# A change to a kernel

A Trainium2 kernel in raw Bass. Each change is traced through the code before it is run; then its result is given, and at the end why.

## The inputs

From the reference program:

~~~python
D_MODEL = 1024
BATCH = 1
SEQ = 256
DEPTH = 1
CHUNK = 64
P_DIM = 256
SB_HEAD_DIM = 64
SB_WIDTH = 3 * D_MODEL // 8
SB_HEADS = SB_WIDTH // SB_HEAD_DIM
SB_QBLOCK = 128
ML_HEADS = 4
ML_WIDTH = 3 * D_MODEL // 8
ML_HEAD_DIM = ML_WIDTH // ML_HEADS
CONV_K = 4
SGU_WIDTH = D_MODEL - SB_WIDTH - ML_WIDTH
SGU_GROUPS = 4
SGU_GROUP_DIM = SGU_WIDTH // SGU_GROUPS
SGU_BLOCK = 128
IN_SPLITS = (SB_WIDTH, SB_WIDTH, SB_WIDTH, ML_WIDTH, ML_WIDTH, ML_WIDTH, ML_WIDTH, ML_HEADS, ML_HEADS, SGU_WIDTH, SGU_WIDTH)
N_IN = 3 * SB_WIDTH + 4 * ML_WIDTH + 2 * ML_HEADS + 2 * SGU_WIDTH
N_GROUPS = 4
EXPERTS_PER_GROUP = 8
N_EXPERTS = N_GROUPS * EXPERTS_PER_GROUP
TOP_K = 2
D_EXPERT = D_MODEL // 4
MOE_BLOCK = 512
EPS = 1e-6
F32 = jnp.float32
CONV_WIDTH = D_MODEL
CONV_TAPS = 31
DIFF_HEADS = 8
DIFF_HEAD_DIM = 64
DIFF_V_DIM = 2 * DIFF_HEAD_DIM
QK_WIDTH = DIFF_HEADS * 2 * DIFF_HEAD_DIM
ATTN_WIDTH = DIFF_HEADS * DIFF_V_DIM
ROPE_THETA = 500000.0
Q_BLOCK = 128
TOP_K_2 = 8
def setup_inputs(seed=0):
    out = dict(first_inputs(seed))
    for name, value in second_inputs(seed + 1).items():
        if name != "x":
            out[name + "_2"] = value
    return out
def setup_inputs(seed=0):
    import zlib
    import numpy as np
    out = dict(_drawn_inputs(seed))
    spreads = {}
    factors = {'conv_b': 3.664,
     'igate_b': 46.644,
     'sgu_ln_b': 3.869,
     'router_gb': 3.415,
     'router_eb': 2.961,
     'ple_norm_g': 2.904,
     'norm1_g_2': 2.667,
     'conv_dw_b_2': 4.176,
     'conv_ln_g_2': 3.118,
     'conv_ln_b_2': 7.364,
     'b_pw2_2': 5.397,
     'q_norm_g_2': 4.268,
     'k_norm_g_2': 5.502,
     'lambda_q1_2': 124.96,
     'lambda_k1_2': 124.312,
     'lambda_q2_2': 7.469,
     'lambda_k2_2': 4.346,
     'subln_g_2': 2.757}
    for name, (base, spread) in spreads.items():
        noise = np.random.default_rng([zlib.crc32(name.encode()), seed]).standard_normal(out[name].shape)
        drawn = base * np.exp(spread * noise) if base else spread * noise
        out[name] = __import__('jax').numpy.asarray(drawn.astype(out[name].dtype))
    for name, factor in factors.items():
        out[name] = (out[name] * factor).astype(out[name].dtype)
    return out
~~~

## The kernel

This version passes the check below. Parts that the changes do not touch are left out, as marked.

~~~python
import contextlib
import math
import numpy as np
import concourse.bass as bass
from concourse import mybir
F32 = mybir.dt.float32
I32 = mybir.dt.int32
BF16 = mybir.dt.bfloat16
F32R = mybir.dt.float32r
ALU = mybir.AluOpType
ACT = mybir.ActivationFunctionType
AX = mybir.AxisListType
P = 128
T = 256
TT = T // P
D = 1024
KC = D // P
EPS = 1e-6
RING = 6
SLOT = KC * 512
SBW, SBH, SBD = 384, 6, 64
MLW, MLH, MLD = 384, 4, 96
SGW, SGG, SGD = 256, 4, 64
CONV_K = 4
TAPS = 31
AH, AD = 8, 64
ROT = 8
THETA = 500000.0
LAMBDA0 = 0.2
ROUTED_SCALE = 2.5
TWO_PI = 2 * math.pi
R_N1, R_YG, R_PLE, R_SGB, R_C = 0, 8, 16, 24, 28
N_ROWS = 36
OFF = 1024
JOB = 32
PER = 4
JOBS = 84
PINNED = 2 * PER
GU_SLOTS, DOWN_SLOTS = 7, 4
ACC, BG, BT, BD = 0, 4, 5, 6
ROUND_INT = float(2 ** 23)
FIRST, APART = 1000000, 20000
class Moe:
    pass
def rounds(eng, m, ev, body):
    body(0)
    with eng.Fori(1, m.FIXED) as it:
        body(it)
    eng.wait_ge(ev(m.p + "list"), 1)
    n = all_rounds(eng, m)
    with eng.Fori(0, (m.most - m.FIXED) // 8) as c:
        with eng.If(n > c * 8 + m.FIXED):
            with eng.Fori(0, 8) as k:
                g = c * 8 + k + m.FIXED
                with eng.If(n > g):
                    body(g)
def all_rounds(eng, m):
    return eng.value_load(m.lst[0:1, m.L_ALL:m.L_ALL + 1], min_val=m.FIXED, max_val=m.most)
def wait_if(eng, sem, value):
    if not isinstance(value, int) or value > 0:
        eng.wait_ge(sem, value)
def moe_sp_first(sp, m, ev, first, last):
    for e in range(first, last):
        slot = m.gu_slot(e)
        if m.before[slot]:
            sp.wait_ge(ev(m.before[slot][0]), m.before[slot][1])
        m.load_gu(sp, slot, e, ev(f"w_in{slot}"))
def moe_sp(sp, m, ev):
    def down(slot, e, sem):
        sp.dma_start(m.dring[:, slot, :], m.w_down[bass.ds(e, 1)].rearrange("o (p k) n -> p (o k n)", p=P)).then_inc(sem, 16)
    def expert(at):
        if at < PINNED:
            return at
        return sp.value_load(m.lst[0:1, m.L_X + at:m.L_X + at + 1], min_val=0, max_val=m.E - 1)
    def load_gu(at):
        slot, e = m.gu_slot(at), expert(at)
        m.load_gu(sp, slot, e, ev(f"w_in{slot}"))
    def load_down(at):
        down(at % DOWN_SLOTS, expert(at), ev(f"w_in_d{at % DOWN_SLOTS}"))
    sp.wait_ge(ev(m.p + "tok3"), 3 * TT)
    sp.wait_ge(ev(m.over[0]), m.over[1])
    sp.wait_ge(ev(m.p + "oneh"), 1)
    for at in range(PER):
        load_down(at)
    load_gu(RING)
    for i in range(1, m.NQ):
        e = expert(PER * i + 3)
        sp.wait_ge(ev(m.p + "gu"), m.begin[i])
        m.load_gu(sp, m.gu_slot(PER * i + 3), e, ev(f"w_in{m.gu_slot(PER * i + 3)}"))
        e = expert(PER * i)
        sp.wait_ge(ev(m.p + "down"), 2 * m.begin[i])
        down(0, e, ev("w_in_d0"))
        for j in range(1, PER):
            load_down(PER * i + j)
        if i == 1:
            sp.wait_ge(ev(m.p + "order"), 1)
        if i + 1 < m.NQ:
            for j in range(PER, PER + 3):
                load_gu(PER * i + j)
    sp.wait_ge(ev(m.p + "list"), 1)
    n = all_rounds(sp, m)
    def pair(g, gu_done):
        down_done = g * 2
        both = [sp.value_load(m.lst[0:1, bass.ds(g + (2 + j) * JOBS, 1)], min_val=0, max_val=m.E - 1) for j in range(2)]
        sp.wait_ge(ev(m.p + "gu"), gu_done)
        for j in range(2):
            slot = m.gu_slot(m.E + j)
            m.load_gu(sp, slot, both[j], ev(m.p + "more_gu"))
        sp.wait_ge(ev(m.p + "down"), down_done)
        for j in range(2):
            down(j, both[j], ev(m.p + "more_down"))
    with sp.If(n > m.FIXED):
        pair(m.FIXED, m.begin[m.NQ - 1])
        with sp.Fori(0, (m.most - m.FIXED) // 8) as c:
            with sp.If(n > c * 8 + m.FIXED + 1):
                with sp.Fori(0, 8) as k:
                    g = c * 8 + k + (m.FIXED + 1)
                    with sp.If(n > g):
                        pair(g, g)
def part_out(act, m, ev, part):
    for t in range(TT):
        if part:
            act.wait_ge(ev(m.p + "rest"), 2 * part - 1 + t)
        src = m.rest[t] if part else m.tokens[:, t, :]
        act.copy(m.tok3[:, part * TT + t, :].rearrange("q (k p) -> q k p", k=KC),
                 src.rearrange("q (p k) -> q k p", k=KC)).then_inc(ev(m.p + "tok3"), 1)
def moe_pool(pool, m, ev):
    E, NQ = m.E, m.NQ
    loose = dict(allow_small_or_imprecise_dtypes=True)
    at = m.rank_at.rearrange("p (i j) -> p i j", j=PER)
    pool.iota(at[:, :, 0:2], pattern=[[2, NQ], [1, 2]], base=PINNED // 2, channel_multiplier=0, **loose)
    pool.iota(at[:, :, 2:4], pattern=[[-2, NQ], [-1, 2]], base=E - 1 + PINNED // 2, channel_multiplier=0, **loose)
    pool.iota(m.tie, pattern=[[-1, E]], base=0, channel_multiplier=0, **loose)
    pool.iota(m.tie_col, pattern=[[0, 1]], base=0, channel_multiplier=-1, **loose)
    pool.drain()
    pool.iota(m.rank_at[:, 0:PINNED], pattern=[[1, PINNED]], base=0, channel_multiplier=0, **loose)
    pool.iota(m.tie[:, 0:PINNED], pattern=[[-APART, PINNED]], base=FIRST, channel_multiplier=0, **loose)
    pool.iota(m.tie_col[0:PINNED, :], pattern=[[0, 1]], base=FIRST, channel_multiplier=-APART, **loose)
    usual = 2 if m.R.count(2) > m.R.count(1) else 1
    base2 = m.base[:, NQ:].rearrange("p (i h) -> p i h", h=2)
    under2 = m.under.rearrange("p (i h) -> p i h", h=2)
    pool.memset(m.seg[:, 0:NQ], float(usual))
    pool.memset(m.base[:, 0:NQ], -1.0)
    pool.memset(m.lim[:, 0:NQ], 1.0)
    pool.memset(m.lim[:, NQ:], 0.0)
    pool.memset(base2[:, :, 0:1], 1.0 + 2 * (usual - 1))
    pool.memset(base2[:, :, 1:2], 1.0)
    pool.memset(under2[:, :, 0:1], 1.0 - usual - 0.25 / JOB)
    pool.memset(under2[:, :, 1:2], -0.25 / JOB)
    pool.drain()
    for i in range(PINNED // PER, NQ):
        if m.R[i] != usual:
            pool.memset(m.seg[:, i:i + 1], float(m.R[i]))
            pool.memset(base2[:, i, 0:1], 1.0 + 2 * (m.R[i] - 1))
            pool.memset(under2[:, i, 0:1], 1.0 - m.R[i] - 0.25 / JOB)
    for i in range(PINNED // PER):
        pool.memset(m.seg[:, i:i + 1], float(m.R[i]))
        pool.memset(m.lim[:, i:i + 1], float(m.R[i]))
# ... lines 159 to 161 left out
    for part in range(2):
        for t in range(TT):
            pool.wait_ge(ev(m.p + "tok3"), 2 * part + t + 1)
            src = m.rest[t] if part else m.tokens[:, t, :]
            pool.tensor_tensor(m.rest[t].rearrange("q (p k) -> q p k", k=KC), src.rearrange("q (p k) -> q p k", k=KC),
                               m.tok3[:, part * TT + t, :].rearrange("q (k p) -> q p k", k=KC), ALU.subtract)
            pool.drain().then_inc(ev(m.p + "rest"), 1)
def moe_act(act, m, ev, ps):
    def rows_out(at, r):
        act.wait_ge(ev(m.p + "T"), at)
        act.copy(m.xsT[:, 4 * r:4 * r + 4, :].rearrange("p a b -> p (a b)"), ps[:, BT, :]).then_inc(ev(m.p + "Te"), 1)
    rows_out(1, 0)
    rows_out(2, 1)
    def one(g):
        wait_if(act, ev(m.p + "hid"), g)
        act.wait_ge(ev(m.p + "gu"), g + 1)
        act.activation(m.sg, ps[:, BG, 0:256], ACT.Silu).then_inc(ev(m.p + "silu"), 1)
        rows_out(g * 2 + 3, 0)
        rows_out(g * 2 + 4, 1)
        wait_if(act, ev(m.p + "split"), g)
        act.wait_ge(ev(m.p + "down"), g * 2 + 1)
        act.activation(m.ys[:, 0:512], ps[:, BD, :], ACT.Copy, scale=m.sc[:, 1:2]).then_inc(ev(m.p + "ya"), 1)
    rounds(act, m, ev, one)
def moe_dve(dve, m, ev, ps, shared=None):
    E = m.E
    def columns(experts, firsts):
        for j in range(PER):
            dve.tensor_tensor(m.oneh[:, :, JOB * j:JOB * j + JOB], firsts[j // 2].unsqueeze(1).to_broadcast([P, TT, JOB]),
                              m.pos[:, :, experts[j]].to_broadcast([P, TT, JOB]), ALU.is_equal)
            dve.tensor_copy(m.tgs[:, :, 1 + j:2 + j], m.gate[:, :, experts[j]])
        dve.drain()
        dve.tensor_copy(m.oneb, m.oneh)
        dve.drain().then_inc(ev(m.p + "oneh"), 1)
    def onehot(g):
        packed = dve.value_load(m.lst[0:1, bass.ds(g, 1)], min_val=0, max_val=2 ** 24 - 1)
        chunks = dve.value_load(m.lst[0:1, bass.ds(g + JOBS, 1)], min_val=0, max_val=255)
        columns([bass.ds((packed >> (6 * j)) & (m.E - 1), 1) for j in range(PER)],
                [m.iota[:, bass.ds(((chunks >> (4 * h)) & 15) * JOB, JOB)] for h in range(2)])
    def pinned(r):
        i = max(i for i in range(m.NQ) if m.begin[i] <= r)
        chunk = JOB * (r - m.begin[i])
        columns([slice(PER * i + j, PER * i + j + 1) for j in range(PER)], [m.iota[:, chunk:chunk + JOB]] * 2)
    def slot_columns():
        dve.tensor_copy(m.scn[:, 0:1], ps[:, BG, 256:257])
        dve.tensor_tensor_reduce(out=m.own, in0=ps[:, BG, 257:257 + PER], in1=m.group, scale=1.0, scalar=0.0, op0=ALU.mult,
                                 op1=ALU.add, accum_out=m.scn[:, 1:2])
# ... lines 208 to 217 left out
    dve.wait_ge(ev(m.p + "permp"), 1)
    dve.tensor_copy(m.order, ps[:, BD, 0:E])
    dve.drain()
    dve.tensor_copy(m.lst[0:1, m.L_X:m.L_X + E], m.order[0:1, :])
    dve.tensor_copy(m.sorted, ps[:, BD, E:2 * E])
    dve.drain().then_inc(ev(m.p + "order"), 1)
    dve.wait_ge(ev(m.p + "T"), 2)
    pinned(1)
# ... lines 226 to 228 left out
    dve.drain().then_inc(ev(m.p + "list"), 1)
    def one(g):
        dve.wait_ge(ev(m.p + "silu"), g + 1)
        dve.tensor_tensor(m.hid, m.sg, ps[:, BG, 256:512], ALU.mult).then_inc(ev(m.p + "hid"), 1)
        dve.wait_ge(ev(m.p + "hT"), g + 1)
        dve.tensor_copy(m.hidT.rearrange("p a b -> p (a b)"), ps[:, BG, 0:256])
        slot_columns()
        dve.drain().then_inc(ev(m.p + "hTe"), 1)
        wait_if(dve, ev(m.p + "comb"), g)
        dve.tensor_scalar(m.S, m.iota[:, T:2 * T], m.sc[:, 0:1], None, ALU.is_equal).then_inc(ev(m.p + "S"), 1)
        dve.wait_ge(ev(m.p + "T"), g * 2 + 4)
        onehot(g + 2)
        dve.wait_ge(ev(m.p + "down"), g * 2 + 2)
        dve.tensor_scalar(m.ys[:, 512:1024], ps[:, BD + 1, :], m.sc[:, 1:2], None, ALU.mult)
        dve.drain()
        dve.wait_ge(ev(m.p + "ya"), g + 1)
        dve.tensor_copy(m.high, m.ys)
        dve.tensor_copy(m.sc, m.scn)
        dve.drain()
        dve.tensor_tensor(m.low, m.ys, m.high.bitcast(F32), ALU.subtract)
        dve.drain().then_inc(ev(m.p + "split"), 1)
    rounds(dve, m, ev, one)
def moe_pe(pe, m, ev, ps, shared=None):
    def slots():
        for t in range(TT):
            last = pe.matmul(ps[:, BG, 256:257 + PER], m.oneh[:, t, :], m.tgs[:, t, :],
                             start=(t == 0), stop=(t == TT - 1), skip_group_check=True)
        return last
    def pick(r):
        for c in range(4):
            f = slice((4 * r + c) * P, (4 * r + c + 1) * P)
            for part in range(3):
                for t in range(TT):
                    last = pe.matmul(ps[:, BT, c * P:(c + 1) * P], m.tok3[:, part * TT + t, f], m.oneb[:, t, :],
                                     start=(part + t == 0), stop=(part == 2 and t == TT - 1))
        last.then_inc(ev(m.p + "T"), 1)
    def combine():
        for t in range(TT):
            for n in range(2):
                for part in (m.high, m.low):
                    last = pe.matmul(ps[:, ACC + 2 * t + n, :], m.S[:, t * P:(t + 1) * P],
                                     part[:, n * 512:(n + 1) * 512], start=False, stop=True,
                                     skip_group_check=True)
        last.then_inc(ev(m.p + "comb"), 1)
# ... lines 273 to 282 left out
    if shared:
        shared()
    pe.wait_ge(ev(m.p + "sc0"), 1)
    def one(g, gu, down, gu_here=(), down_here=()):
        pe.wait_ge(ev(m.p + "Te"), g * 2 + 2)
        wait_if(pe, ev(m.p + "hTe"), g)
        for name, value in gu_here:
            pe.wait_ge(ev(name), value)
        for k in range(KC):
            for j in range(PER):
                rows = slice(JOB * j, JOB * j + JOB)
                last = pe.matmul(ps[rows, BG, :], m.xsT[:, k, rows], m.gu(gu[j], k), start=(k == 0),
                                 stop=(k == KC - 1), skip_group_check=True)
        last.then_inc(ev(m.p + "gu"), 1)
        if isinstance(g, int) and g == 0:
            pe.wait_ge(ev(m.p + "jobs"), 1)
            for i in range(4):
                last = pe.transpose(ps[0:1, BD + 1, i * JOBS:(i + 1) * JOBS], m.job[0:JOBS, i:i + 1], m.ident[0:JOBS, 0:JOBS])
            last.then_inc(ev(m.p + "jobrows"), 1)
        pe.wait_ge(ev(m.p + "oneh"), g + 2)
        pick(0)
        if not isinstance(g, int) or g > 0:
            pe.wait_ge(ev(m.p + "S"), g)
            pe.wait_ge(ev(m.p + "split"), g)
            combine()
        pe.wait_ge(ev(m.p + "hid"), g + 1)
        slots()
        for k in range(2):
            last = pe.transpose(ps[:, BG, k * P:(k + 1) * P], m.hid.rearrange("q (p k) -> q k p", k=2)[:, k, :], m.ident)
        last.then_inc(ev(m.p + "hT"), 1)
        pe.wait_ge(ev(m.p + "Te"), g * 2 + 3)
        pick(1)
        pe.wait_ge(ev(m.p + "hTe"), g + 1)
        for name, value in down_here:
            pe.wait_ge(ev(name), value)
        for n in range(2):
            for k in range(2):
                for j in range(PER):
                    rows = slice(JOB * j, JOB * j + JOB)
                    last = pe.matmul(ps[rows, BD + n, :], m.hidT[:, k, rows],
                                     m.dring[:, down[j], k * D + n * 512:k * D + n * 512 + 512],
                                     start=(k == 0), stop=(k == 1), skip_group_check=True)
            last.then_inc(ev(m.p + "down"), 1)
    for i in range(m.NQ):
        ats = range(PER * i, PER * i + PER)
        gu_here = [(f"w_in{m.gu_slot(at)}", m.gu_total[m.gu_slot(at)] + m.gu_inc * (at // GU_SLOTS + 1)) for at in ats]
        down_here = [(f"w_in_d{at % DOWN_SLOTS}", m.down_total[at % DOWN_SLOTS] + 16 * (at // DOWN_SLOTS + 1)) for at in ats]
        for r in range(m.R[i]):
            which = (0, 1, 2, 3) if r == 0 or i < PINNED // PER else (0, 1, 0, 1)
            one(m.begin[i] + r, [m.gu_slot(PER * i + w) for w in which], which, () if r else gu_here, () if r else down_here)
    pe.wait_ge(ev(m.p + "list"), 1)
    total = all_rounds(pe, m)
    extra = [m.gu_slot(m.E + j) for j in range(2)]
    with pe.Fori(0, (m.most - m.FIXED) // 8) as c:
        with pe.If(total > c * 8 + m.FIXED):
            with pe.Fori(0, 8) as k:
                with pe.If(total > c * 8 + k + m.FIXED):
                    nth = c * 8 + k + 1
                    one(c * 8 + k + m.FIXED, [extra[0], extra[1]] * 2, (0, 1, 0, 1),
                        [(m.p + "more_gu", nth * (2 * m.gu_inc))], [(m.p + "more_down", nth * 32)])
    pe.wait_ge(ev(m.p + "S"), total)
    pe.wait_ge(ev(m.p + "split"), total)
    combine()
    pe.drain().then_inc(ev(m.p + "acc"), 1)
def route_lists_pe(pe, m, ev, ps):
    pe.wait_ge(ev(m.p + "mask"), 1)
    E = m.E
    b = ps[:, BG, :]
    pe.matmul(b[:, 0:E], m.before_tri, m.mask[:, 0, :], start=True, stop=True)
    pe.matmul(b[:, E:2 * E], m.ones, m.mask[:, 0, :], start=True, stop=False)
    pe.matmul(b[:, E:2 * E], m.before_tri, m.mask[:, 1, :], start=False, stop=True)
    pe.matmul(b[:, 2 * E:3 * E], m.ones, m.mask[:, 0, :], start=True, stop=False)
    pe.matmul(b[:, 2 * E:3 * E], m.ones, m.mask[:, 1, :], start=False, stop=True)
    for t in range(TT):
        last = pe.matmul(ps[0:E, BT, 0:1], m.mask[:, t, :], m.ones[:, 0:1], start=(t == 0), stop=(t == TT - 1))
    last.then_inc(ev(m.p + "posp"), 1)
def positions(dve, m, ev, ps):
    E = m.E
    dve.tensor_scalar(m.numbers[0:E, :], m.ones[0:E, :], m.pcol[0:E], None, ALU.mult)
    dve.wait_ge(ev(m.p + "ranks"), 1)
    dve.wait_ge(ev(m.p + "posp"), 1)
    b = ps[:, BG, :]
    dve.scalar_tensor_tensor(m.pos, b[:, 0:2 * E].rearrange("p (t e) -> p t e", t=TT), 1.0, m.mask, ALU.add, ALU.mult)
    dve.scalar_tensor_tensor(m.key[0:E, :], b[0:E, 2 * E:3 * E], 64.0, m.tie[0:E, :], ALU.mult, ALU.add)
    dve.scalar_tensor_tensor(m.key_col[0:E, :], ps[0:E, BT, 0:1], 64.0, m.tie_col[0:E, :], ALU.mult, ALU.add)
    dve.tensor_copy(m.st[0:E, 0:1], ps[0:E, BT, 0:1])
    dve.drain()
    dve.tensor_scalar(m.pos, m.pos, -1.0, None, ALU.add)
    dve.drain()
def ranks(dve, m, ev):
    E = m.E
    dve.tensor_scalar(m.more[0:E, :], m.key[0:E, :], m.key_col[0:E, :], None, ALU.is_gt)
    dve.tensor_scalar(m.counts[0:E, :], m.ones[0:E, :], m.st[0:E, 0:1], None, ALU.mult)
    dve.drain()
    dve.tensor_reduce(m.rank[0:E, :], m.more[0:E, :], AX.X, ALU.add)
    dve.drain()
    dve.tensor_scalar(m.perm[0:E, :], m.rank_at[0:E, :], m.rank[0:E, :], None, ALU.is_equal)
    dve.drain().then_inc(ev(m.p + "perm"), 1)
def job_lists(dve, m, ev):
    E, NQ = m.E, m.NQ
    c = m.sorted.rearrange("p (x h) -> p x h", h=2)
    over = m.seg[:, NQ:]
    dve.tensor_tensor(over, c[:, :, 0], c[:, :, 1], ALU.max)
    dve.drain()
# ... lines 387 to 391 left out
    dve.drain()
    dve.tensor_tensor_scan(m.end, m.ones[:, 0:3 * NQ], m.seg, 0.0, ALU.mult, ALU.add)
    dve.drain()
    dve.tensor_copy(m.lst[0:1, m.L_ALL:m.L_ALL + 1], m.end[0:1, 3 * NQ - 1:3 * NQ])
    dve.tensor_scalar(m.past, m.end, m.pcol, None, ALU.is_le)
    dve.tensor_tensor(m.begun, m.end, m.seg, ALU.subtract)
# ... lines 398 to 409 left out
    dve.tensor_tensor_reduce(out=m.junk, in0=m.begun, in1=m.base, scale=1.0, scalar=0.0, op0=ALU.mult, op1=ALU.add,
                             accum_out=base)
    dve.tensor_tensor(m.picked[:, :, 0:NQ], m.order.rearrange("p (i j) -> p j i", j=PER),
                      m.begun[:, 0:NQ].unsqueeze(1).to_broadcast([P, PER, NQ]), ALU.mult)
    for h in (0, 2):
        dve.tensor_tensor(m.picked[:, h:h + 2, NQ:], m.order.rearrange("p (x j) -> p j x", j=2),
                          m.begun[:, NQ:].unsqueeze(1).to_broadcast([P, 2, 2 * NQ]), ALU.mult)
    dve.drain()
    dve.tensor_reduce(m.abcd, m.picked, AX.X, ALU.add)
# ... lines 419 to 435 left out
def build_program(nc, A, out):
    ctx = contextlib.ExitStack()
    with ctx:
        def sb(name, shape, dt=F32):
            return ctx.enter_context(nc.sbuf_tensor(name, shape, dt))
        sems = {}
        def ev(name):
            if name not in sems:
                sems[name] = nc.alloc_semaphore(name=name)
            return sems[name]
        def renew():
            old = [name for name in sems if not name.startswith("w_in")]
            nc.clear_and_free_semaphores([sems.pop(name) for name in old])
        BIG, FAR = 1e30, 3e38
        loose = dict(allow_small_or_imprecise_dtypes=True)
        ring = sb("ring", [P, RING, SLOT])
        x_tm = sb("x_tm", [P, TT, D])
        WORK = 16032
# ... lines 454 to 456 left out
        work = big[:, TT * D + KC * T:]
        dring = big[:, 0:DOWN_SLOTS * 2 * D].rearrange("p (s x) -> p s x", s=DOWN_SLOTS)
        DOWNS = DOWN_SLOTS * 2 * D - TT * D - KC * T
        pcol = sb("pcol", [P, 1])
# ... lines 461 to 474 left out
        EPSC = eps_c[:, 0:1]
        parts = sb("parts", [P, TT, D], F32R)
        slot_tok = sb("slot_tok", [P, T], F32R)
        mod = nc.dram_tensor("mod", [1, 6 * D], F32, kind="Internal").ap()
# ... lines 479 to 485 left out
        ps = ctx.enter_context(nc.psum_tensor("ps", [P, 8, 512], F32))
        def carver(at=0):
            at = [at]
            def take(name, shape):
                n = 1
                for d in shape[1:]:
                    n *= d
                v = work[0:shape[0], at[0]:at[0] + n]
                at[0] += n
                assert at[0] <= WORK, (name, at[0])
                if len(shape) == 3:
                    v = v.rearrange("p (a b) -> p a b", a=shape[1])
                if len(shape) == 4:
                    v = v.rearrange("p (a b c) -> p a b c", a=shape[1], b=shape[2])
                return v
            return take
        mb = carver()
        qaT = mb("qaT", [P, 3, T])
# ... lines 504 to 524 left out
        def moe_buffers(prefix, E, group_rounds, beyond):
            m = Moe()
            take = carver(DOWNS)
            m.p, m.E, m.NQ = prefix, E, E // PER
            m.over = ("sh_d", 1) if prefix == "b_" else ("router", 2)
            m.R = group_rounds
            m.begin = [sum(m.R[:i]) for i in range(m.NQ)]
            m.FIXED = sum(m.R)
            m.most = m.FIXED + beyond
            assert len(m.R) == m.NQ and m.most + 2 <= JOBS
            m.iota, m.tok, m.tokens = iota[:], tok, hn_tm
            m.ident, m.ones, m.before_tri = ident[:], ones[:, 0:P], tri[:]
            m.pcol, m.group, m.dring = pcol[:, 0:1], group[:], dring
            gu7 = take("gu7", [P, 4096])
            m.gu_data = lambda slot: ring[:, slot, 0:4096] if slot < RING else gu7
            m.lst = take("lst", [1, JOBS * 4 + E + 1]).bitcast(I32)
            m.L_X, m.L_ALL = JOBS * 4, JOBS * 4 + E
# ... lines 542 to 545 left out
            m.tie_col, m.key_col, m.rank = (take(n, [P, 1]) for n in ("tie_col", "key_col", "rank"))
            m.seg, m.base, m.lim, m.end, m.past, m.begun, m.junk = (take(n, [P, 3 * m.NQ]) for n in (
                "seg", "base", "lim", "end", "past", "begun", "junk"))
            m.under = take("under", [P, 2 * m.NQ])
            m.order, m.sorted = take("order", [P, E]), take("sorted", [P, E])
            m.st = take("st", [P, 8])
            m.abcd, m.dif, m.job = take("abcd", [P, PER]), take("dif", [P, 2]), take("job", [P, 4])
# ... lines 553 to 569 left out
            m.take = carver()
            return m
        m1 = moe_buffers("a_", 32, [1, 2, 1, 1, 1, 1, 1, 1], 16)
        rw = m1.take("rw", [P, KC, 36])
# ... lines 574 to 584 left out
        pg = m1.take("pg", [P, TT, D])
        def load_gu1(eng, slot, e, sem):
            for j, w in enumerate((A["w_gate"], A["w_up"])):
                eng.dma_start(m1.gu_data(slot)[:, 2048 * j:2048 * j + 2048],
                              w[0][bass.ds(e, 1)].rearrange("o (p k) n -> p (o k n)", p=P)).then_inc(sem, 16)
        m1.load_gu, m1.gu_inc, m1.w_down = load_gu1, 32, A["w_down"][0]
        m1.gu = lambda slot, k: m1.gu_data(slot).rearrange("p (j k n) -> p j k n", j=2, k=KC)[:, :, k, :]
        mc = carver()
        UPAD = TAPS - 1
# ... lines 594 to 635 left out
        out_tm = hn_tm
        def load_gu2(eng, slot, e, sem):
            eng.dma_start(m2.gu_data(slot), A["w_exp_gu_2"][0][bass.ds(e, 1)].rearrange(
                "o (p k) n -> p (o k n)", p=P)).then_inc(sem, 16)
        m2.load_gu, m2.gu_inc, m2.w_down = load_gu2, 16, A["w_exp_down_2"][0]
        m2.gu = lambda slot, k: m2.gu_data(slot)[:, k * 512:(k + 1) * 512]
        def colblock(w, c0, n):
            return w[:, c0:c0 + n].rearrange("(k p) n -> p k n", p=P)
        w_in = A["w_in"][0]
        slot_total = [0] * (RING + 1)
        slot_user = [None] * (RING + 1)
        n_loads = 0
        loads = []
        def slot_view(slot, k, n):
            return ring[:, slot, 0:k * n].rearrange("p (k n) -> p k n", k=k)
        def add_load(src, k, n, by, value):
            nonlocal n_loads
            slot = n_loads % RING
            slot_total[slot] += 16
            loads.append(dict(dst=slot_view(slot, k, n), src=src, slot=slot, free=slot_user[slot], here=slot_total[slot]))
            slot_user[slot] = (by, value)
            n_loads += 1
            return len(loads) - 1
        down_total = [0] * DOWN_SLOTS
        def add_moe(m):
            m.before = slot_user[:]
            m.gu_total, m.down_total = slot_total[:], down_total[:]
            base = n_loads % RING
            m.gu_slot = lambda at: (base + at % GU_SLOTS) % RING if at % GU_SLOTS < RING else RING
            for e in range(m.E):
                slot_total[m.gu_slot(e)] += m.gu_inc
                down_total[e % DOWN_SLOTS] += 16
            for slot in range(RING):
                slot_user[slot] = (m.p + "acc", 1)
        L_IN = [add_load(colblock(w_in, c * 384, 384), KC, 384, "proj", n)
                for c, n in enumerate((5, 8, 10, 14, 18, 20, 22))]
        L_IN.append(add_load(colblock(w_in, 2696, 512), KC, 512, "proj", 24))
        L_ADA = [add_load(colblock(A["w_ada_2"][0], n * 512, 512), KC, 512, "ada_part", n + 1) for n in range(12)]
        L_OUT = [add_load(colblock(A["w_out"][0], n * 512, 512), KC, 512, "o_proj", 2 * n + 2) for n in range(2)]
        N_MIX = len(loads)
        add_moe(m1)
        L_PLE = [add_load(colblock(A["ple_gate_w"][0], n * 512, 512), KC, 512, "ple_g", 2 * n + 2) for n in range(2)]
        L_PROJ = add_load(A["ple_proj_w"][0].rearrange("(k p) n -> p k n", p=P), 2, D, "ple_p", 4)
        w_in2 = A["w_in_2"][0]
        def cols2(c, by, value):
            return add_load(colblock(w_in2, 512 * c, 512), KC, 512, by, value)
        L_A = [cols2(c, "u_proj", v) for c, v in ((0, 8), (2, 8), (1, 16), (3, 16))]
        L_QKV = [cols2(4 + c, "qkv", 2 * c + 2) for c in range(6)]
        L_G = [cols2(10 + (c + 2) % 4, "gates2", 2 * c + 2) for c in range(4)]
        L_PW = [add_load(colblock(A["w_pw2_2"][0], n * 512, 512), KC, 512, "pw", 2 * n + 2) for n in range(2)]
        L_O2 = [add_load(colblock(A["w_out_2"][0], n * 512, 512), KC, 512, "o2", 2 * n + 2) for n in range(2)]
        L_SGU = add_load(colblock(A["w_sh_gu_2"][0], 0, 512), KC, 512, "sh_gu", 4)
        L_SD = add_load(A["w_sh_down_2"][0].rearrange("(k p) n -> p k n", p=P), 2, D, "sh_d", 1)
        add_moe(m2)
        NUM = (7, 3)
        def load(sp, i):
            x = loads[i]
            if x["free"]:
                sp.wait_ge(ev(x["free"][0]), x["free"][1])
            sp.dma_start(x["dst"], x["src"]).then_inc(ev(f"w_in{x['slot']}"), 16)
        def norm(act, ready, name):
            act.preload_act_table(ACT.Ln)
            if ready:
                act.wait_ge(ev(ready), 1)
            for t in range(TT):
                act.activation(parts[:, t, :], x_tm[:, t, :], ACT.Square, accum_out=stat[:, t:t + 1])
            act.drain()
            act.activation(stat[:, 2:4], stat[:, 0:2], ACT.Ln, scale=1.0 / D, bias=EPSC)
            act.drain()
            act.activation(stat[:, 4:6], stat[:, 2:4], ACT.Exp, scale=-0.5).then_inc(ev(name), 1)
        def chunks_out(act, name, done, gain=None):
            for c in range(KC):
                act.wait_ge(ev(name), c // 2 + 1)
                kw = {} if gain is None else dict(scale=cols[:, gain + c:gain + c + 1])
                act.activation(hT[:, c, :], ps[:, 4 + c // 2, (c % 2) * T:(c % 2 + 1) * T], ACT.Copy, **kw)
            act.drain().then_inc(ev(done), 1)
        def scale_rows(dve, name, gain=None, out=hn_tm):
            dve.wait_ge(ev(name), 1)
            for t in range(TT):
                if gain is None:
                    dve.tensor_scalar(out[:, t, :], x_tm[:, t, :], stat[:, 4 + t:5 + t], None, ALU.mult)
                else:
                    dve.scalar_tensor_tensor(out[:, t, :], x_tm[:, t, :], stat[:, 4 + t:5 + t], gain, ALU.mult,
                                             ALU.mult)
        def arrived(pe, i):
            pe.wait_ge(ev(f"w_in{loads[i]['slot']}"), loads[i]["here"])
        def transposes(pe, src, bank0, name):
            for c in range(KC):
                for t in range(TT):
                    last = pe.transpose(ps[:, bank0 + c // 2, (c % 2) * T + t * P:(c % 2) * T + (t + 1) * P],
                                        src[:, t, c * P:(c + 1) * P], ident[:])
                if c % 2:
                    last.then_inc(ev(name), 1)
        with nc.Block() as first:
            @first.sync
            def _(sp):
                xv = A["x"][0].rearrange("(t p) d -> p t d", p=P)
                for t in range(TT):
                    sp.dma_start(x_tm[:, t, :], xv[:, t, :]).then_inc(ev("x_in"), 16)
                def rowdma(dst, src):
                    sp.dma_start(dst, src).then_inc(ev("rows_in"), 16)
# ... lines 737 to 744 left out
                rowdma(rows96[32:40, :], A["conv_b"][0].rearrange("(j c) -> j c", c=MLD))
                sp.dma_start(gate_w[:], colblock(w_in, 2688, 8)).then_inc(ev("gatew_in"), 16)
                sp.dma_start(gate_b[:, 0:1], A["igate_b"].rearrange("a h -> h a")).then_inc(ev("gatew_in"), 16)
                sp.dma_start(gate_b[:, 1:2], A["fgate_b"].rearrange("a h -> h a")).then_inc(ev("gatew_in"), 16)
                for i in range(RING):
                    load(sp, i)
                sp.dma_start(bada[:], A["b_ada_2"][0].rearrange("(n c) -> n c", c=512)).then_inc(ev("bada_in"), 16)
                for i in range(RING, N_MIX):
                    load(sp, i)
                moe_sp_first(sp, m1, ev, 0, PER)
# ... lines 755 to 760 left out
                sp.dma_start(rb[:, 4:36], A["router_eb"].to_broadcast([P, 32])).then_inc(ev("rw_in"), 16)
                moe_sp_first(sp, m1, ev, PER, RING)
                moe_sp(sp, m1, ev)
                sp.wait_ge(ev("a_acc"), 1)
# ... lines 765 to 811 left out
                def keep_causal(buf, strict):
                    blk = buf.rearrange("p (a c) -> p a c", a=3)[:, 0:3:2, :]
                    pool.affine_select(out=blk, in_=blk, compare_op=ALU.is_ge, fill=0.0, base=-1 if strict else 0,
                                       pattern=[[0, 2], [1, P]], channel_multiplier=-1).then_inc(
                                           ev("sb_masked") if strict else ev("ml_masked"), 1)
                def mod_row(n):
                    pool.wait_ge(ev("ada_out"), n + 1)
                    pool.dma_start(mod[:, n * 512:(n + 1) * 512], modst[:]).then_inc(ev("mod_out"), 16)
# ... lines 820 to 852 left out
                def take(dst, view, func=ACT.Copy, **kw):
                    nonlocal g
                    act.wait_ge(ev("proj"), g + 1)
                    act.activation(dst, view(ps[:, g % 4, :]), func, **kw).then_inc(ev("proj_evac"), 1)
                    g += 1
# ... lines 858 to 874 left out
                def conv_silu():
                    act.wait_ge(ev("conv"), 1)
                    act.activation(qkT, qkT, ACT.Silu).then_inc(ev("qk_ready"), 1)
                    act.dma_start(sgw, A["sgu_w"][0].rearrange("g t s -> t g s")).then_inc(ev("sgu_in"), 16)
                    act.dma_start(lnb[:, 0, :], A["sgu_ln_g"].to_broadcast([P, SGW])).then_inc(ev("sgu_in"), 16)
                    act.dma_start(lnb[:, 1, :], A["sgu_ln_b"].to_broadcast([P, SGW])).then_inc(ev("sgu_in"), 16)
                def gate_ln():
                    act.activation(gT[:, 2, :], gT[:, 1, :], ACT.Abs)
                    act.drain()
                    act.activation(gT[:, 3, :], gT[:, 2, :], ACT.Exp, scale=-1.0)
                    act.drain()
                    act.activation(gT[:, 4, :], gT[:, 3, :], ACT.Ln, bias=1.0).then_inc(ev("f_ln"), 1)
                def ada(n):
                    act.wait_ge(ev("ada_part"), n + 1)
                    if n >= 1:
                        act.wait_ge(ev("ada_bc"), n)
                    act.copy(adap[:], ps[:, 2, :]).then_inc(ev("ada_row"), 1)
# ... lines 892 to 917 left out
                def rstd(n, ready, name, width):
                    act.preload_act_table(ACT.Ln)
                    act.wait_ge(ev(ready), 1)
                    act.activation(stat[:, 24:24 + n], stat[:, 24:24 + n], ACT.Ln, scale=1.0 / width, bias=EPSC)
                    act.drain()
                    act.activation(stat[:, 24:24 + n], stat[:, 24:24 + n], ACT.Exp, scale=-0.5).then_inc(ev(name), 1)
# ... lines 924 to 978 left out
                def conv_taps(taps):
                    for k in taps:
                        dve.drain()
                        for j in range(2 * MLH):
                            if k == 0:
                                last = dve.tensor_scalar(qkT[:, j, :], cT[:, j, 0:T], cols96[:, j:j + 1],
                                                         cols96[:, 32 + j:33 + j], ALU.mult, ALU.add)
                            else:
                                last = dve.scalar_tensor_tensor(qkT[:, j, :], cT[:, j, k:k + T],
                                                                cols96[:, 8 * k + j:8 * k + j + 1], qkT[:, j, :],
                                                                ALU.mult, ALU.add)
                    return last
# ... lines 991 to 1004 left out
                def ada(n):
                    dve.wait_ge(ev("ada_bc"), n + 1)
                    if n:
                        dve.wait_ge(ev("mod_out"), 16 * n)
                    dve.tensor_copy(modst[:], ps[0:1, 3, :]).then_inc(ev("ada_out"), 1)
# ... lines 1010 to 1058 left out
                def sumsq(dst, src, junk, shape3):
                    dve.tensor_tensor(junk, src, src, ALU.mult)
                    dve.drain()
                    return dve.tensor_reduce(dst, junk, AX.X, ALU.add)
# ... lines 1063 to 1208 left out
                def group(m, n, lhs, rhs):
                    nonlocal g
                    if g >= 4:
                        pe.wait_ge(ev("proj_evac"), g - 3)
                    for k in range(KC):
                        last = pe.matmul(ps[0:m, g % 4, 0:n], lhs(k), rhs(k), start=(k == 0), stop=(k == KC - 1))
                    last.then_inc(ev("proj"), 1)
                    g += 1
                    return last
# ... lines 1218 to 1249 left out
                def sb_z(h):
                    b, c = SBD * (h % 2), h // 2
                    bank = ps[:, 4 + h % 2, :]
                    if h >= 2:
                        pe.wait_ge(ev("sb_weights"), h - 1)
                    kk, qq = kaT[b:b + SBD, c, :], qaT[b:b + SBD, c, :]
                    pe.matmul(bank[:, 0:T], kk[:, 0:P], qq, start=True, stop=True)
                    pe.matmul(bank[:, T:T + P], kk[:, P:T], qq[:, P:T], start=False, stop=True,
                              skip_group_check=True).then_inc(ev("sb_z"), 1)
                def sb_r(h):
                    pe.wait_ge(ev("sb_masked"), 2 * h + 1)
                    bank, s = ps[:, 4 + h % 2, :], spb[:, h % 2, :]
                    kw = dict(start=False, stop=True, skip_group_check=True)
                    pe.matmul(bank[:, 0:T], ntri[:], s[:, 0:T], **kw)
                    pe.matmul(bank[:, P:T], nones[:], s[:, T:T + P], **kw)
                    pe.matmul(bank[:, T:T + P], ntri[:], s[:, T:T + P], **kw).then_inc(ev("sb_r"), 1)
                def sb_y(h):
                    pe.wait_ge(ev("sb_masked"), 2 * h + 2)
                    a = amt[:, h % 2, :]
                    o = slice(h * SBD, (h + 1) * SBD)
                    pe.matmul(ps[:, 0, o], a[:, 0:P], va[:, 0, o], start=True, stop=True)
                    pe.matmul(ps[:, 1, o], a[:, P:T], va[:, 0, o], start=True, stop=False)
                    pe.matmul(ps[:, 1, o], a[:, T:T + P], va[:, 1, o], start=False, stop=True).then_inc(ev("sb_y"), 1)
# ... lines 1273 to 1293 left out
                def ml_m(pair):
                    if pair:
                        pe.wait_ge(ev("ml_decay"), 2)
                    for h in (2 * pair, 2 * pair + 1):
                        last = pe.matmul(ps[:, 6, (h % 2) * T:(h % 2 + 1) * T], sel4[:, h, :], gT[:, 5, :],
                                         start=True, stop=True)
                    last.then_inc(ev("ml_m"), 1)
                def ml_s(h):
                    bank = ps[:, 4 + h % 2, :]
                    if h < 2:
                        pe.wait_ge(ev("sb_weights"), SBH)
                    else:
                        pe.wait_ge(ev("ml_p"), h - 1)
                    kk, qq = qkT[:, MLH + h, :], qkT[:, h, :]
                    pe.matmul(bank[:, 0:T], kk[:, 0:P], qq, start=True, stop=True)
                    pe.matmul(bank[:, T:T + P], kk[:, P:T], qq[:, P:T], start=False, stop=True,
                              skip_group_check=True).then_inc(ev("ml_s"), 1)
# ... lines 1311 to 1321 left out
                def ml_y(h):
                    a = spb[:, h % 2, :]
                    o = slice(h * (MLD + 1), (h + 1) * (MLD + 1))
                    pe.wait_ge(ev("ml_p"), h + 1)
                    pe.matmul(ps[:, NUM[0], o], a[:, 0:P], vba[:, 0, h, :], start=True, stop=True)
                    pe.matmul(ps[:, NUM[1], o], a[:, P:T], vba[:, 0, h, :], start=True, stop=False)
                    pe.matmul(ps[:, NUM[1], o], a[:, T:T + P], vba[:, 1, h, :], start=False, stop=True).then_inc(ev("ml_y"), 1)
# ... lines 1329 to 1385 left out
        def gate_bank(g):
            return (2, 3, 0, 2, 0, 1, 0, 1)[g]
        with nc.Block() as second:
            @second.sync
            def _(sp):
                def small(dst, src, name="c2_in"):
                    sp.dma_start(dst, src).then_inc(ev(name), 16)
                def vec(v, n=D):
                    return v.to_broadcast([P, n])
# ... lines 1395 to 1436 left out
            def _(pool):
                pool.memset(uT[:, :, 0:UPAD], 0.0)
                pool.memset(cmask, 0.0)
                for j in range(ROT):
                    pool.memset(invf[:, j:j + 1], float(np.float32(THETA) ** np.float32(-j / ROT)))
                pool.drain()
                blk = cmask.rearrange("p (a c) -> p a c", a=3)[:, 0:3:2, :]
                pool.affine_select(out=blk, in_=blk, compare_op=ALU.is_ge, fill=-1e30, base=0,
                                   pattern=[[0, 2], [-1, P]], channel_multiplier=1)
                pool.drain().then_inc(ev("c2_consts"), 1)
                pool.wait_ge(ev("h6_ready"), 1)
                moe_pool(pool, m2, ev)
            @second.scalar
            def _(act):
                def gate_out(g):
                    act.wait_ge(ev("gates2"), g + 1)
                    dst = (ga, gc)[g // 4]
                    act.copy(dst[:, g % 2, (g % 4) // 2 * 512:(g % 4) // 2 * 512 + 512], ps[:, gate_bank(g), :]).then_inc(
                        ev("gates2_out"), 1)
# ... lines 1456 to 1500 left out
                def weights(h):
                    act.wait_ge(ev("at_max"), h + 1)
                    for mp in range(2):
                        for t, (a, b) in enumerate(((0, P), (P, 3 * P))):
                            v = pbuf[:, h % 2, mp, a:b]
                            j = 4 * (h % 2) + 2 * mp + t
                            act.activation(v, v, ACT.Exp, scale=AD ** -0.5, bias=st2[:, 72 + j:73 + j],
                                           accum_out=st2[:, 80 + j:81 + j])
                    act.drain().then_inc(ev("at_p"), 1)
# ... lines 1510 to 1551 left out
            def _(dve):
                def modulated(name, bc, sc, sh):
                    dve.scalar_tensor_tensor(sc, sc, 1.0, bc, ALU.add, ALU.mult)
                    dve.drain()
                    scale_rows(dve, name, sc)
                    dve.drain()
                    for t in range(TT):
                        dve.tensor_tensor(hn_tm[:, t, :], hn_tm[:, t, :], sh, ALU.add)
# ... lines 1560 to 1610 left out
                def qk_norm(j, x):
# ... lines 1612 to 1624 left out
                    for t in range(TT):
# ... lines 1626 to 1632 left out
                        dve.tensor_tensor(x2, g4[:, t, 2], g4[:, t, 3], ALU.add)
                    dve.drain().then_inc(ev("k2_ready" if j else "q2_ready"), 1)
                dve.wait_ge(ev("dw_ready"), 1)
                conv(0, 1)
# ... lines 1637 to 1648 left out
                def maxima(h):
                    dve.wait_ge(ev("at_s"), h + 1)
                    for mp in range(2):
                        for t, (a, b) in enumerate(((0, P), (P, 3 * P))):
                            j = 4 * (h % 2) + 2 * mp + t
                            dve.tensor_tensor_reduce(out=pbuf[:, h % 2, mp, a:b], in0=ps[:, 4 + 2 * (h % 2) + mp, a:b],
                                                     in1=cmask[:, a:b], scale=1.0, scalar=-3e38, op0=ALU.add, op1=ALU.max,
                                                     accum_out=st2[:, 72 + j:73 + j])
                    j = 72 + 4 * (h % 2)
                    dve.drain()
                    dve.tensor_scalar(st2[:, j:j + 4], st2[:, j:j + 4], -AD ** -0.5, None, ALU.mult).then_inc(ev("at_max"), 1)
# ... lines 1660 to 1665 left out
                def head_out(h):
                    dve.wait_ge(ev("at_o"), h + 1)
                    ot = o_tm[:, :, h * P:(h + 1) * P]
                    dve.tensor_copy(ot, ps[:, 3, 0:2 * P].rearrange(
                        "p (t d) -> p t d", t=TT)).then_inc(ev("at_oe"), 1)
                    dve.drain()
                    osq = lnm.rearrange("p (t d) -> p t d", t=TT)
                    dve.tensor_tensor(osq, ot, ot, ALU.mult)
                    dve.drain()
                    dve.tensor_reduce(st2[:, 0:16].rearrange("p (t h) -> p t h", t=TT)[:, :, h], osq, AX.X, ALU.add)
# ... lines 1676 to 1796 left out
            def _(pe):
                def product(bank, lhs, rhs, name=None, kk=KC, start=True):
                    for k in range(kk):
                        last = pe.matmul(bank, lhs(k), rhs(k), start=(k == 0 and start), stop=(k == kk - 1))
                    if name:
                        last.then_inc(ev(name), 1)
                def tok_tile(t):
                    return lambda k: hT[:, k, t * P:(t + 1) * P]
# ... lines 1805 to 1821 left out
                for g in range(12):
# ... lines 1823 to 1827 left out
                    product(ps[:, 4 + g % 4, :], tok_tile(g % 2), lambda k: w[:, k, :], "qkv")
                def gate(g, first=True, last=True):
                    if first and g % 2 == 0:
                        arrived(pe, L_G[g // 2])
                    w = loads[L_G[g // 2]]["dst"]
                    for k in range(0 if first else KC // 2, KC if last else KC // 2):
                        mm = pe.matmul(ps[:, gate_bank(g), :], hT[:, k, (g % 2) * P:(g % 2 + 1) * P], w[:, k, :],
                                       start=(k == 0), stop=(k == KC - 1))
                    if last:
                        mm.then_inc(ev("gates2"), 1)
# ... lines 1838 to 1848 left out
                def scores(h):
                    if h >= 2:
                        pe.wait_ge(ev("at_max"), h - 1)
                    for mp in range(2):
                        b, bank = AD * mp, ps[:, 4 + 2 * (h % 2) + mp, :]
                        q, k = qT[b:b + AD, h, :], kT[b:b + AD, h, :]
                        pe.matmul(bank[:, 0:P], q[:, 0:P], k[:, 0:P], start=True, stop=True)
                        last = pe.matmul(bank[:, P:3 * P], q[:, P:T], k, start=True, stop=True)
                    last.then_inc(ev("at_s"), 1)
# ... lines 1858 to 1925 left out
INPUTS = [
# ... lines 1927 to 1934 left out
def kernel(**inputs):
# ... lines 1936 to 1941 left out
    for name in INPUTS:
        a = _np.ascontiguousarray(inputs[name])
        arrays["in_" + name] = a
        aps[name] = nc.dram_tensor("in_" + name, a.shape, _mybir.dt.from_np(a.dtype), kind="ExternalInput").ap()
    out = nc.dram_tensor("out_x", (1, T, D), F32, kind="ExternalOutput").ap()
# ... lines 1947 to 1950 left out
~~~

## The check

Each version is built for the chip and then run in the instruction-level simulator with its race detector on. The run must end, and the outputs must be finite and agree with the reference within bounds. A version can fail by a data race, a semaphore race, a deadlock, NaN or inf, wrong values, a read of memory that it has not written, or a refusal by the build. The simulator fills memory that was never written with NaN and refuses most reads of bytes that still belong to an earlier tile.

## Change 1, to the kernel above

~~~diff
--- before.py
+++ after.py
@@ -59,12 +59,17 @@
 def wait_if(eng, sem, value):
     if not isinstance(value, int) or value > 0:
         eng.wait_ge(sem, value)
+def place(at):
+    return at - at % PER + (at + PER // 2) % PER
+def read_by(m, s):
+    i = s // PER
+    return m.begin[i] + (1 if s % PER < 2 and i >= PINNED // PER else m.R[i])
 def moe_sp_first(sp, m, ev, first, last):
-    for e in range(first, last):
-        slot = m.gu_slot(e)
+    for s in range(first, last):
+        slot = m.gu_slot(s)
         if m.before[slot]:
             sp.wait_ge(ev(m.before[slot][0]), m.before[slot][1])
-        m.load_gu(sp, slot, e, ev(f"w_in{slot}"))
+        m.load_gu(sp, slot, place(s), ev(f"w_in{slot}"))
 def moe_sp(sp, m, ev):
     def down(slot, e, sem):
         sp.dma_start(m.dring[:, slot, :], m.w_down[bass.ds(e, 1)].rearrange("o (p k) n -> p (o k n)", p=P)).then_inc(sem, 16)
@@ -72,31 +77,39 @@
         if at < PINNED:
             return at
         return sp.value_load(m.lst[0:1, m.L_X + at:m.L_X + at + 1], min_val=0, max_val=m.E - 1)
-    def load_gu(at):
-        slot, e = m.gu_slot(at), expert(at)
+    def load_gu(s):
+        slot, e = m.gu_slot(s), expert(place(s))
+        if s >= GU_SLOTS:
+            sp.wait_ge(ev(m.p + "gu"), read_by(m, s - GU_SLOTS))
         m.load_gu(sp, slot, e, ev(f"w_in{slot}"))
-    def load_down(at):
-        down(at % DOWN_SLOTS, expert(at), ev(f"w_in_d{at % DOWN_SLOTS}"))
+    def load_down(s):
+        e = expert(place(s))
+        if s >= DOWN_SLOTS:
+            sp.wait_ge(ev(m.p + "down"), 2 * read_by(m, s - DOWN_SLOTS))
+        down(s % DOWN_SLOTS, e, ev(f"w_in_d{s % DOWN_SLOTS}"))
+    def load_gu_pair(s):
+        for x in (s, s + 1):
+            if x < m.E:
+                load_gu(x)
     sp.wait_ge(ev(m.p + "tok3"), 3 * TT)
     sp.wait_ge(ev(m.over[0]), m.over[1])
     sp.wait_ge(ev(m.p + "oneh"), 1)
-    for at in range(PER):
-        load_down(at)
+    for s in range(PER):
+        load_down(s)
     load_gu(RING)
+    sp.wait_ge(ev(m.p + "order"), 1)
+    load_gu(RING + 1)
     for i in range(1, m.NQ):
-        e = expert(PER * i + 3)
-        sp.wait_ge(ev(m.p + "gu"), m.begin[i])
-        m.load_gu(sp, m.gu_slot(PER * i + 3), e, ev(f"w_in{m.gu_slot(PER * i + 3)}"))
-        e = expert(PER * i)
-        sp.wait_ge(ev(m.p + "down"), 2 * m.begin[i])
-        down(0, e, ev("w_in_d0"))
-        for j in range(1, PER):
-            load_down(PER * i + j)
-        if i == 1:
-            sp.wait_ge(ev(m.p + "order"), 1)
-        if i + 1 < m.NQ:
-            for j in range(PER, PER + 3):
-                load_gu(PER * i + j)
+        at_once = m.R[i - 1] == 1 or i <= PINNED // PER
+        load_down(PER * i)
+        load_down(PER * i + 1)
+        if not at_once:
+            load_gu_pair(PER * i + 5)
+        load_down(PER * i + 2)
+        load_down(PER * i + 3)
+        if at_once:
+            load_gu_pair(PER * i + 5)
+        load_gu_pair(PER * i + 7)
     sp.wait_ge(ev(m.p + "list"), 1)
     n = all_rounds(sp, m)
     def pair(g, gu_done):
@@ -325,11 +338,13 @@
             last.then_inc(ev(m.p + "down"), 1)
     for i in range(m.NQ):
         ats = range(PER * i, PER * i + PER)
-        gu_here = [(f"w_in{m.gu_slot(at)}", m.gu_total[m.gu_slot(at)] + m.gu_inc * (at // GU_SLOTS + 1)) for at in ats]
-        down_here = [(f"w_in_d{at % DOWN_SLOTS}", m.down_total[at % DOWN_SLOTS] + 16 * (at // DOWN_SLOTS + 1)) for at in ats]
+        gu_here = [(f"w_in{m.gu_slot(s)}", m.gu_total[m.gu_slot(s)] + m.gu_inc * (s // GU_SLOTS + 1)) for s in ats]
+        down_here = [(f"w_in_d{s % DOWN_SLOTS}", m.down_total[s % DOWN_SLOTS] + 16 * (s // DOWN_SLOTS + 1)) for s in ats]
         for r in range(m.R[i]):
             which = (0, 1, 2, 3) if r == 0 or i < PINNED // PER else (0, 1, 0, 1)
-            one(m.begin[i] + r, [m.gu_slot(PER * i + w) for w in which], which, () if r else gu_here, () if r else down_here)
+            places = [place(PER * i + w) for w in which]
+            one(m.begin[i] + r, [m.gu_slot(s) for s in places], [s % DOWN_SLOTS for s in places], () if r else gu_here,
+                () if r else down_here)
     pe.wait_ge(ev(m.p + "list"), 1)
     total = all_rounds(pe, m)
     extra = [m.gu_slot(m.E + j) for j in range(2)]
~~~

### Trace

1. Hunks in order.
 - Hunk 1a adds `place(at)`, which swaps the halves of each group of four, and `read_by(m, s)`, a round count built from `m.begin` and `m.R`.
 - Hunk 1b: `moe_sp_first` now counts stream positions `s` and loads expert `place(s)` into `gu_slot(s)`, still on `w_in{slot}`.
 - Hunk 2a: `load_gu(s)` and `load_down(s)` carry their own waits on `gu` and `down`; `load_gu_pair` is new.
 - Hunk 2b: the prelude of `moe_sp` becomes four downs, `load_gu(RING)`, the wait on `order`, `load_gu(RING + 1)`. The loop over `i` is rewritten with `load_down` and `load_gu_pair`. Buffers: `ring`, `gu7`, `dring`.
 - Hunk 3: `moe_pe` passes slots through `place` and states `gu_here` and `down_here` in stream positions. PSUM banks and shapes are unchanged.

2. `place` by hand: 4i gives 4i + 2 + 2 % 4 handled inside the group: at % 4 of 0, 1, 2, 3 gives 2, 3, 0, 1. It is its own inverse. SP loads expert position `place(s)` at stream position s, and PE reads expert position w at stream position `place(PER * i + w)`. For i = 0, `places` is [2, 3, 0, 1], and s = 2 holds expert 0. The pairing agrees for every group, and for `dring` through `s % DOWN_SLOTS`.

3. Slots for m1. The loads before `add_moe(m1)` number 7 + 1 + 12 + 2 = 22, so `base` = 22 % 6 = 4. `gu_slot(s)` for s = 0..6 is 4, 5, 0, 1, 2, 3, 6, then repeats: s = 7 is slot 4, s = 8 is slot 5, s = 9 is slot 0. `m.begin` from `[1, 2, 1, 1, 1, 1, 1, 1]` is [0, 1, 3, 4, 5, 6, 7, 8], and FIXED = 9.

4. Does `read_by` free a slot too early? Groups 0 and 1 use `which` = (0, 1, 2, 3) in all rounds, and `i >= PINNED // PER` is false there, so `m.begin[i] + m.R[i]` covers every round. In later groups, rounds after the first use (0, 1, 0, 1), whose places are at s % 4 of 2 and 3. Positions with s % 4 below 2 are read only in the first round, so `m.begin[i] + 1` is right. `gu` rises on the last gate/up matmul of a round and `down` rises twice a round. The Trainium skill's TensorE page has matmuls complete in program order, so one increment on the last stands for the round. No early overwrite.

5. Are unwritten bytes of `m.lst` read? `expert(at)` loads from `m.lst` only for `at >= PINNED` = 8, and `place` keeps a position in its group, so only s >= 8 does so. The prelude runs `sp.wait_ge(ev(m.p + "order"), 1)` before any such load, and DVE increments `order` after a drain behind the copy into `m.L_X`. The early position of the wait raises the question whether `order` needs a later SP load. Its printed path is `permp`, then `m.order`, with no `gu` wait between; the producer of `permp` in `moe_pe` is partly left out. The printed `permp` result sits in bank `BD`, which the down matmuls of round 0 write. Nothing printed makes this wait depend on a later load.

6. Which stream positions receive a gate/up load? Listing them:
 - `moe_sp_first(sp, m1, ev, 0, PER)` and `(PER, RING)`: s = 0, 1, 2, 3, 4, 5.
 - `load_gu(RING)`: s = 6, no wait since 6 < GU_SLOTS.
 - `load_gu(RING + 1)`: s = 7, waiting for gu >= `read_by(0)` = 1.
 - i = 1: `load_gu_pair(PER * i + 5)` is 9, 10; `load_gu_pair(PER * i + 7)` is 11, 12.
 - i = 2: 13, 14, 15, 16.
 - i = 7: 33 to 36, all cut by `if x < m.E`; i = 6 gives 29, 30, 31, with 32 cut.
 The loop covers 4i + 5 to 4i + 8, so its first trip starts at 9. The prelude ends at 7, because the call is the single `load_gu`, not the pair. Position s = 8 is absent from the list.

7. Can another line load s = 8? The removed code had `for j in range(PER, PER + 3): load_gu(PER * i + j)` at i = 1, covering 8, 9, 10. That block is gone. `pair(g, gu_done)` increments `more_gu`, not `w_in`, and runs after the loop. No printed line supplies it.

8. What does PE expect? For i = 2, `ats` = 8..11, and `gu_here` contains (`w_in5`, `m.gu_total[5] + 32 * (8 // 7 + 1)`). `gu_total[5]` counts loads 5, 11 and 17: 48. The wait value is 48 + 64 = 112. After s = 1 the semaphore stands at 48 + 32 = 80.

9. Could a later load on slot 5 reach 112 by accident? The next position on slot 5 is s = 15, loaded in trip i = 2. Trace SP up to it.
 - i = 1: downs 4 to 7 wait for down >= 2 * 1 = 2; round 0 of PE uses s = 0..3, all loaded, so it passes. gu 9 and 10 wait for gu >= 1. gu 11 and 12 wait for `read_by(4)` = `read_by(5)` = 1 + 2 = 3.
 - PE rounds 1 and 2 use s = 4..7, with downs 4..7 loaded, so gu reaches 3 and down reaches 6.
 - i = 2: `at_once` holds since `i <= PINNED // PER`. Downs 8 to 11 wait for down >= 2 * 3 = 6, met. gu 13 waits for `read_by(6)` = 3, met; gu 14 for `read_by(7)` = 3, met. gu 15 waits for `read_by(8)` = `m.begin[2] + 1` = 4.
 gu = 4 needs PE round 3, the first round of group 2. Round 3 stands before its matmuls at `pe.wait_ge` on `w_in5` >= 112. SP waits for PE and PE waits for SP.

10. Does anything else release either side? `w_in5` is also incremented by later `load` calls, but these follow `sp.wait_ge(ev("a_acc"), 1)` on the same SP queue, behind the blocked wait. `gu` is incremented only by PE in `one`. Both waits stand for ever, on any schedule.

11. Does something else fail sooner, in rounds 0 to 2? Group 1 needs `w_in4` >= its total plus 64 for s = 7, supplied by `load_gu(RING + 1)` after gu >= 1. The old content of slot 4 was s = 0, read in round 0 only. `dring` slot 0 is rewritten for s = 4 after down >= 2, when both output halves of round 0 are done. `gu7` gets s = 6 after the `over` wait, as before, and s = 13 after gu >= 3. Each load on a `w_in` semaphore waits on the reading of the earlier load, which itself waited for the full count, so no two loads share a count. Rounds 0 to 2 show no race, and every operand keeps its earlier form.

12. Weighing: the reordering, the reuse counts and the list reads hold in the printed lines. The missing load of s = 8 is met with certainty in the first MoE, at round 3: PE at `w_in5` >= 112 with 80 present, SP at gu >= 4 with 3 present. Lines left out of `moe_pe` and `moe_dve` do not issue SP loads in what is printed. The forecast is a deadlock.

Verdict before the run: it deadlocks (chance of passing: 3 in 100).

### Result

The version deadlocked.

~~~text
DeadlockException: Deadlock detected!
simulate(): machine quiescent with 11 timeline(s) still parked — deadlock:
  Core 0: PE waits for SP, SP waits for PE.
  The program has branches, so an instruction said to be still to come may never run.
  Core 0: PE is stuck at I-3514 (EventSemaphore, just before kernel.py:307): w_in5 (Sem108) is 80 and must be >= 112. SP I-321 (DMACopy, kernel.py:603) would add 16, but comes 1 instruction after I-12983, where SP is stuck; 18 more instructions would add to it.
  Core 0: SP is stuck at I-12983 (FusedRegOps, just before kernel.py:603): a_gu (Sem126) is 3 and must be >= 4. PE I-3547 (Matmult, kernel.py:307) would add 1, but comes 33 instructions after I-3514, where PE is stuck; 6 more instructions would add to it.
  Core 0: ACT is stuck at I-1472 (Activation, kernel.py:191): a_gu (Sem126) is 3 and must be >= 4. PE I-3547 (Matmult, kernel.py:307) would add 1, but comes 33 instructions after I-3514, where PE is stuck; 6 more instructions would a
~~~

## Trying a fix

Steps 6 to 10 found this fault: stream position 8 has no load, so PE waits for `w_in5` >= 112 at 80 and SP for `a_gu` >= 4 at 3. A repair has to load position 8 behind `order` and before position 15; completing the prelude's pair does both, for both MoEs.

~~~diff
--- before.py
+++ after.py
@@ -99,5 +99,5 @@
     load_gu(RING)
     sp.wait_ge(ev(m.p + "order"), 1)
-    load_gu(RING + 1)
+    load_gu_pair(RING + 1)
     for i in range(1, m.NQ):
         at_once = m.R[i - 1] == 1 or i <= PINNED // PER
~~~

The prelude now loads 7 and 8, and the loop goes on from 9 to `m.E` - 1, each once. Position 8 waits for `gu` >= `read_by(m, 1)`, the count that position 7 already needs, and brings `w_in5` to 112. Its list entry is written before `order`. Later rounds were never reached, so a fault there, or in the second MoE's partly hidden `m.R`, could still show; the slot arithmetic of the printed lines speaks against it. Chance of passing: 92 in 100.

The patched version passed the check.

The run confirms that the patch cures the fault: both MoEs run to the end with values in bounds (simulator only, not run on a chip). The reordered stream is kept, and the one added load waits for no round beyond the one that position 7 already awaits. The printed code shows no other place to mend.

## Why change 1 failed

The deciding rule comes from the code: every count awaited needs an increment that does not itself depend on that wait. Before the change the ranges met without a gap, since the old prelude ended at position 6 and the first trip began with 7. The Trainium skill's page on debugging hangs lists unsatisfiable semaphore waits as a cause, so a chip would hang too (not run).

The trace in hindsight. Step 6 decided it by listing the loaded positions; steps 8 and 9 supplied the counts that the message prints. In step 2, "4i gives 4i + 2 + 2 % 4" evaluates to 4i + 4, while `place(4i)` is 4i + 2. The mapping 2, 3, 0, 1 that follows is right, and the deciding steps do not use the bad expression.

Step 5 on `order` rested partly on left-out lines. The message, with SP parked at the later wait on `a_gu`, shows that SP had passed it in the first MoE, and the patched version passes it in both. Step 11 found no earlier fault in rounds 0 to 2, and the patched version shows none there or in the later rounds that the first run never reached.

To carry over. When a prefetch loop is rewritten so that its prelude and trips cover new index ranges, list every position loaded and compare it with every position the consumer waits for, especially where prelude meets first trip.
